# Start phase of the first layer: conditioning broadcast kept in PSUM, late PSUM pool opening, forced issue order and a new matmul order

A Trainium2 kernel in Tile, reviewed for correctness before it was run.

## The reference

~~~python
import math
import jax, jax.numpy as jnp
from jax import lax
import numpy as np
D_MODEL = 1024
BATCH = 1
SEQ = 512
DEPTH = 2
HEAD_DIM = 64
D_MIX = D_MODEL
N_MIXERS = 4
N_GROUP_HEADS = D_MIX // (N_MIXERS * HEAD_DIM)
QB = 128
NEG = -1e30
TINY = 1e-30
BIG = 1e9
RMS_EPS = 1e-6
SWA_HEADS = N_GROUP_HEADS
SWA_KV_HEADS = 2
SWA_WINDOW = 128
MLA_HEADS = N_GROUP_HEADS
MLA_Q_RANK = 3 * D_MODEL // 16
MLA_KV_RANK = D_MODEL // 8
MLA_NOPE = 64
MLA_ROPE = 32
MLA_V = 64
ROPE_THETA = 10000.0
NSA_HEADS = N_GROUP_HEADS
NSA_CMP_LEN = 32
NSA_CMP_STRIDE = 16
NSA_CMP_HIDDEN = 128
NSA_SEL_BLOCK = 64
NSA_TOPN = 16
NSA_WINDOW = 512
NSA_N_BRANCH = 3
MOBA_HEADS = N_GROUP_HEADS
MOBA_BLOCK = 256
MOBA_TOPK = 3
D_FF = 4 * D_MODEL
N_ALIBI = SWA_HEADS + NSA_HEADS + MOBA_HEADS
N_ADA = 6
SWA_COLS = (SWA_HEADS + 2 * SWA_KV_HEADS) * HEAD_DIM
MLA_COLS = MLA_Q_RANK + MLA_KV_RANK + MLA_ROPE
NSA_COLS = NSA_HEADS * HEAD_DIM + 2 * NSA_N_BRANCH * HEAD_DIM + NSA_N_BRANCH * NSA_HEADS
MOBA_COLS = 3 * MOBA_HEADS * HEAD_DIM
D_IN = SWA_COLS + MLA_COLS + NSA_COLS + MOBA_COLS
kernel_name = 'hybrid_parallel_heads_swa_mla_nsa_moba'
def alibi_slopes():
    s = np.array([2.0 ** (-8.0 * (i + 1) / N_ALIBI) for i in range(N_ALIBI)], np.float32)
    return jnp.asarray(s[0::3]), jnp.asarray(s[1::3]), jnp.asarray(s[2::3])
def split_last(a, sizes):
    offs = np.cumsum([0] + list(sizes))
    return [a[..., int(offs[i]):int(offs[i + 1])] for i in range(len(sizes))]
def heads(t, n):
    B, S, W = t.shape
    return t.reshape(B, S, n, W // n).transpose(0, 2, 1, 3)
def merge_heads(t):
    B, H, S, d = t.shape
    return t.transpose(0, 2, 1, 3).reshape(B, S, H * d)
def unblock(o):
    nq, B, H, qb, d = o.shape
    return o.transpose(1, 2, 0, 3, 4).reshape(B, H, nq * qb, d)
def rmsnorm(x, g):
    xf = x.astype(jnp.float32)
    y = xf * lax.rsqrt(jnp.mean(xf * xf, axis=-1, keepdims=True) + RMS_EPS)
    return (y * g.astype(jnp.float32)).astype(x.dtype)
def rope(x, pos):
    half = x.shape[-1] // 2
    freqs = ROPE_THETA ** (-jnp.arange(half, dtype=jnp.float32) / half)
    ang = pos[:, None] * freqs[None, :]
    cos, sin = jnp.cos(ang), jnp.sin(ang)
    x1 = x[..., :half].astype(jnp.float32)
    x2 = x[..., half:].astype(jnp.float32)
    return jnp.concatenate([x1 * cos - x2 * sin, x1 * sin + x2 * cos], axis=-1).astype(x.dtype)
def masked_softmax(s, mask, sink=None):
    s = jnp.where(mask, s.astype(jnp.float32), NEG)
    m = jnp.max(s, axis=-1, keepdims=True)
    if sink is not None:
        m = jnp.maximum(m, sink)
    e = jnp.where(mask, jnp.exp(s - m), 0.0)
    den = jnp.sum(e, axis=-1, keepdims=True)
    if sink is not None:
        den = den + jnp.exp(sink - m)
    return e / jnp.maximum(den, TINY)
def banded_attention(q, k, v, window, slopes, sink=None):
    B, KVH, G, S, d = q.shape
    nq = S // QB
    nb = window // QB
    kw = (nb + 1) * QB
    def band(t):
        tb = t.reshape(B, KVH, nq, QB, d)
        tp = jnp.pad(tb, ((0, 0), (0, 0), (nb, 0), (0, 0), (0, 0)))
        return jnp.concatenate([tp[:, :, i:i + nq] for i in range(nb + 1)], axis=3)
    kb, vb = band(k), band(v)
    qb = q.reshape(B, KVH, G, nq, QB, d)
    s = jnp.einsum('bkgnqd,bknsd->bkgnqs', qb, kb) * (d ** -0.5)
    dist = nb * QB + jnp.arange(QB)[:, None] - jnp.arange(kw)[None, :]
    key_pos = (jnp.arange(nq)[:, None] - nb) * QB + jnp.arange(kw)[None, :]
    mask = ((dist >= 0) & (dist < window))[None, :, :] & (key_pos >= 0)[:, None, :]
    bias = -slopes.astype(jnp.float32)[:, :, None, None, None] * dist
    sink_b = None if sink is None else sink.astype(jnp.float32)[None, :, :, None, None, None]
    p = masked_softmax(s.astype(jnp.float32) + bias, mask, sink_b).astype(v.dtype)
    o = jnp.einsum('bkgnqs,bknsd->bkgnqd', p, vb)
    return o.reshape(B, KVH * G, S, d)
def causal_attention_blocks(q, k, v, scale):
    B, H, S, dq = q.shape
    nq = S // QB
    qb = q.reshape(B, H, nq, QB, dq).transpose(2, 0, 1, 3, 4)
    kpos = jnp.arange(S)
    def one(args):
        qi, n = args
        tq = n * QB + jnp.arange(QB)
        s = jnp.einsum('bhqd,bhsd->bhqs', qi, k) * scale
        p = masked_softmax(s, kpos[None, :] <= tq[:, None]).astype(v.dtype)
        return jnp.einsum('bhqs,bhsd->bhqd', p, v)
    return unblock(lax.map(one, (qb, jnp.arange(nq))))
def swa_mixer(z, sinks, slopes):
    G = SWA_HEADS // SWA_KV_HEADS
    q, k, v = split_last(z, [SWA_HEADS * HEAD_DIM, SWA_KV_HEADS * HEAD_DIM, SWA_KV_HEADS * HEAD_DIM])
    q = heads(q, SWA_HEADS)
    B, _, S, d = q.shape
    q = q.reshape(B, SWA_KV_HEADS, G, S, d)
    o = banded_attention(q, heads(k, SWA_KV_HEADS), heads(v, SWA_KV_HEADS), SWA_WINDOW,
                         slopes.reshape(SWA_KV_HEADS, G), sinks.reshape(SWA_KV_HEADS, G))
    return merge_heads(o)
def mla_mixer(z, q_norm_g, kv_norm_g, w_uq, w_ukv):
    cq, ckv, k_pe = split_last(z, [MLA_Q_RANK, MLA_KV_RANK, MLA_ROPE])
    B, S, _ = z.shape
    pos = jnp.arange(S, dtype=jnp.float32)
    q = heads(rmsnorm(cq, q_norm_g) @ w_uq, MLA_HEADS)
    kv = heads(rmsnorm(ckv, kv_norm_g) @ w_ukv, MLA_HEADS)
    q = jnp.concatenate([q[..., :MLA_NOPE], rope(q[..., MLA_NOPE:], pos)], axis=-1)
    k_pe = jnp.broadcast_to(rope(k_pe, pos)[:, None], (B, MLA_HEADS, S, MLA_ROPE))
    k = jnp.concatenate([kv[..., :MLA_NOPE], k_pe], axis=-1)
    v = kv[..., MLA_NOPE:]
    o = causal_attention_blocks(q, k, v, (MLA_NOPE + MLA_ROPE) ** -0.5)
    return merge_heads(o)
def nsa_mixer(z, slopes, pos_k, pos_v, ck_w1, ck_w2, cv_w1, cv_w2):
    d, H = HEAD_DIM, NSA_HEADS
    q, kc, vc, ks, vs, kw, vw, gl = split_last(z, [H * d, d, d, d, d, d, d, NSA_N_BRANCH * H])
    B, S, _ = z.shape
    q = heads(q, H)
    scale = d ** -0.5
    ratio = NSA_CMP_LEN // NSA_CMP_STRIDE
    n_cmp = S // NSA_CMP_STRIDE - ratio + 1
    def compress(t, pos_emb, w1, w2):
        ch = t.reshape(B, S // NSA_CMP_STRIDE, NSA_CMP_STRIDE, d)
        blk = jnp.concatenate([ch[:, i:i + n_cmp] for i in range(ratio)], axis=2) + pos_emb
        return jax.nn.gelu(blk.reshape(B, n_cmp, NSA_CMP_LEN * d) @ w1) @ w2
    k_cmp = compress(kc, pos_k, ck_w1, ck_w2)
    v_cmp = compress(vc, pos_v, cv_w1, cv_w2)
    cmp_end = jnp.arange(n_cmp) * NSA_CMP_STRIDE + NSA_CMP_LEN - 1
    n_sel = S // NSA_SEL_BLOCK
    topn = min(NSA_TOPN, n_sel)
    sel_ratio = NSA_SEL_BLOCK // NSA_CMP_STRIDE
    n_off = sel_ratio + ratio - 1
    k_sel = ks.reshape(B, n_sel, NSA_SEL_BLOCK, d)
    v_sel = vs.reshape(B, n_sel, NSA_SEL_BLOCK, d)
    nq = S // QB
    qb = q.reshape(B, H, nq, QB, d).transpose(2, 0, 1, 3, 4)
    m = slopes.astype(jnp.float32)[None, :, None, None]
    blk_ids = jnp.arange(n_sel)
    bi = jnp.arange(B)[:, None, None]
    nk = topn * NSA_SEL_BLOCK
    def one(args):
        qi, n = args
        tq = n * QB + jnp.arange(QB)
        dist_c = tq[:, None] - cmp_end[None, :]
        s_c = jnp.einsum('bhqd,bcd->bhqc', qi, k_cmp) * scale
        p_c = masked_softmax(s_c.astype(jnp.float32) - m * dist_c, dist_c >= 0)
        o_c = jnp.einsum('bhqc,bcd->bhqd', p_c.astype(v_cmp.dtype), v_cmp)
        pp = jnp.pad(p_c.sum(axis=1), ((0, 0), (0, 0), (ratio - 1, sel_ratio)))
        imp = sum(pp[..., o::sel_ratio][..., :n_sel] for o in range(n_off))
        cur = tq // NSA_SEL_BLOCK
        cand = blk_ids[None, :] <= cur[:, None]
        forced = (blk_ids[None, :] == 0) | (blk_ids[None, :] == cur[:, None]) | (blk_ids[None, :] == cur[:, None] - 1)
        imp = jnp.where(cand, jnp.where(forced, BIG, imp), NEG)
        _, idx = lax.top_k(imp, topn)
        valid = jnp.take_along_axis(jnp.broadcast_to(cand, imp.shape), idx, axis=-1)
        kg = k_sel[bi, idx].reshape(B, QB, nk, d)
        vg = v_sel[bi, idx].reshape(B, QB, nk, d)
        key_pos = (idx[..., None] * NSA_SEL_BLOCK + jnp.arange(NSA_SEL_BLOCK)).reshape(B, QB, nk)
        dist_s = tq[None, :, None] - key_pos
        mask_s = (jnp.repeat(valid, NSA_SEL_BLOCK, axis=-1) & (dist_s >= 0))[:, None]
        s_s = jnp.einsum('bhqd,bqkd->bhqk', qi, kg) * scale
        p_s = masked_softmax(s_s.astype(jnp.float32) - m * dist_s[:, None], mask_s)
        o_s = jnp.einsum('bhqk,bqkd->bhqd', p_s.astype(vg.dtype), vg)
        return o_c, o_s
    o_c, o_s = lax.map(one, (qb, jnp.arange(nq)))
    o_c, o_s = unblock(o_c), unblock(o_s)
    o_w = banded_attention(q[:, None], heads(kw, 1), heads(vw, 1), NSA_WINDOW, slopes[None, :], None)
    g = jax.nn.sigmoid(gl.astype(jnp.float32)).reshape(B, S, NSA_N_BRANCH, H).transpose(0, 3, 1, 2).astype(q.dtype)
    o = g[..., 0:1] * o_c + g[..., 1:2] * o_s + g[..., 2:3] * o_w
    return merge_heads(o)
def moba_mixer(z, slopes):
    d, H = HEAD_DIM, MOBA_HEADS
    q, k, v = [heads(t, H) for t in split_last(z, [H * d] * 3)]
    B, _, S, _ = q.shape
    scale = d ** -0.5
    n_blk = -(-S // MOBA_BLOCK)
    pad = n_blk * MOBA_BLOCK - S
    kp = jnp.pad(k, ((0, 0), (0, 0), (0, pad), (0, 0)))
    vp = jnp.pad(v, ((0, 0), (0, 0), (0, pad), (0, 0)))
    k_blk = kp.reshape(B, H, n_blk, MOBA_BLOCK, d)
    v_blk = vp.reshape(B, H, n_blk, MOBA_BLOCK, d)
    k_mean = jnp.mean(k_blk, axis=3)
    topk = min(MOBA_TOPK, n_blk)
    nq = S // QB
    qb = q.reshape(B, H, nq, QB, d).transpose(2, 0, 1, 3, 4)
    m = slopes.astype(jnp.float32)[None, :, None, None]
    bi = jnp.arange(B)[:, None, None, None]
    hi = jnp.arange(H)[None, :, None, None]
    blk_ids = jnp.arange(n_blk)
    ng = topk * MOBA_BLOCK
    def one(args):
        qi, n = args
        tq = n * QB + jnp.arange(QB)
        cur = (n * QB) // MOBA_BLOCK
        gate = jnp.einsum('bhqd,bhjd->bhqj', qi, k_mean).astype(jnp.float32)
        gate = jnp.where(blk_ids < cur, gate, NEG)
        _, idx = lax.top_k(gate, topk)
        valid = idx < cur
        kg = k_blk[bi, hi, idx].reshape(B, H, QB, ng, d)
        vg = v_blk[bi, hi, idx].reshape(B, H, QB, ng, d)
        key_pos = (idx[..., None] * MOBA_BLOCK + jnp.arange(MOBA_BLOCK)).reshape(B, H, QB, ng)
        s_g = jnp.einsum('bhqd,bhqkd->bhqk', qi, kg) * scale - m * (tq[:, None] - key_pos)
        mask_g = jnp.repeat(valid, MOBA_BLOCK, axis=-1)
        start = cur * MOBA_BLOCK
        k_own = lax.dynamic_slice_in_dim(kp, start, MOBA_BLOCK, axis=2)
        v_own = lax.dynamic_slice_in_dim(vp, start, MOBA_BLOCK, axis=2)
        dist_own = tq[:, None] - (start + jnp.arange(MOBA_BLOCK))[None, :]
        s_o = jnp.einsum('bhqd,bhsd->bhqs', qi, k_own) * scale - m * dist_own
        mask_o = jnp.broadcast_to(dist_own >= 0, s_o.shape)
        p = masked_softmax(jnp.concatenate([s_g, s_o], axis=-1),
                           jnp.concatenate([mask_g, mask_o], axis=-1)).astype(v.dtype)
        return (jnp.einsum('bhqk,bhqkd->bhqd', p[..., :ng], vg)
                + jnp.einsum('bhqs,bhsd->bhqd', p[..., ng:], v_own))
    return merge_heads(unblock(lax.map(one, (qb, jnp.arange(nq)))))
def setup_inputs(seed: int = 0) -> dict:
    key = jax.random.key(seed)
    ks = jax.random.split(key, 24)
    f32 = jnp.float32
    def nrm(k, shape, s):
        return jax.random.normal(k, shape, f32) * s
    return {
        'x': nrm(ks[0], (BATCH, SEQ, D_MODEL), 1.0),
        'c': nrm(ks[1], (BATCH, D_MODEL), 1.0),
        'norm_mix_g': 1.0 + nrm(ks[2], (DEPTH, D_MODEL), 0.02),
        'norm_mlp_g': 1.0 + nrm(ks[3], (DEPTH, D_MODEL), 0.02),
        'w_ada': nrm(ks[4], (DEPTH, D_MODEL, N_ADA * D_MODEL), 0.5 * D_MODEL ** -0.5),
        'b_ada': nrm(ks[5], (DEPTH, N_ADA * D_MODEL), 0.01),
        'w_in': nrm(ks[6], (DEPTH, D_MODEL, D_IN), D_MODEL ** -0.5),
        'w_out': nrm(ks[7], (DEPTH, D_MIX, D_MODEL), D_MIX ** -0.5),
        'swa_sinks': nrm(ks[8], (DEPTH, SWA_HEADS), 1.0),
        'mla_q_norm_g': 1.0 + nrm(ks[9], (DEPTH, MLA_Q_RANK), 0.02),
        'mla_kv_norm_g': 1.0 + nrm(ks[10], (DEPTH, MLA_KV_RANK), 0.02),
        'mla_w_uq': nrm(ks[11], (DEPTH, MLA_Q_RANK, MLA_HEADS * (MLA_NOPE + MLA_ROPE)), MLA_Q_RANK ** -0.5),
        'mla_w_ukv': nrm(ks[12], (DEPTH, MLA_KV_RANK, MLA_HEADS * (MLA_NOPE + MLA_V)), MLA_KV_RANK ** -0.5),
        'nsa_cmp_pos_k': nrm(ks[13], (DEPTH, NSA_CMP_LEN, HEAD_DIM), 0.02),
        'nsa_cmp_pos_v': nrm(ks[14], (DEPTH, NSA_CMP_LEN, HEAD_DIM), 0.02),
        'nsa_cmp_k_w1': nrm(ks[15], (DEPTH, NSA_CMP_LEN * HEAD_DIM, NSA_CMP_HIDDEN), (NSA_CMP_LEN * HEAD_DIM) ** -0.5),
        'nsa_cmp_k_w2': nrm(ks[16], (DEPTH, NSA_CMP_HIDDEN, HEAD_DIM), NSA_CMP_HIDDEN ** -0.5),
        'nsa_cmp_v_w1': nrm(ks[17], (DEPTH, NSA_CMP_LEN * HEAD_DIM, NSA_CMP_HIDDEN), (NSA_CMP_LEN * HEAD_DIM) ** -0.5),
        'nsa_cmp_v_w2': nrm(ks[18], (DEPTH, NSA_CMP_HIDDEN, HEAD_DIM), NSA_CMP_HIDDEN ** -0.5),
        'w_up': nrm(ks[19], (DEPTH, D_MODEL, D_FF), D_MODEL ** -0.5),
        'w_down': nrm(ks[20], (DEPTH, D_FF, D_MODEL), D_FF ** -0.5),
        'final_norm_g': 1.0 + nrm(ks[21], (D_MODEL,), 0.02),
    }
def reference(x, c, norm_mix_g, norm_mlp_g, w_ada, b_ada, w_in, w_out, swa_sinks,
              mla_q_norm_g, mla_kv_norm_g, mla_w_uq, mla_w_ukv,
              nsa_cmp_pos_k, nsa_cmp_pos_v, nsa_cmp_k_w1, nsa_cmp_k_w2, nsa_cmp_v_w1, nsa_cmp_v_w2,
              w_up, w_down, final_norm_g):
    slopes_a, slopes_c, slopes_d = alibi_slopes()
    c_act = jax.nn.silu(c)
    for l in range(DEPTH):
        mod = c_act @ w_ada[l] + b_ada[l]
        sh1, sc1, g1, sh2, sc2, g2 = [t[:, None, :] for t in jnp.split(mod, N_ADA, axis=-1)]
        h = rmsnorm(x, norm_mix_g[l]) * (1.0 + sc1) + sh1
        z = h @ w_in[l]
        za, zb, zc, zd = split_last(z, [SWA_COLS, MLA_COLS, NSA_COLS, MOBA_COLS])
        o = jnp.concatenate([
            swa_mixer(za, swa_sinks[l], slopes_a),
            mla_mixer(zb, mla_q_norm_g[l], mla_kv_norm_g[l], mla_w_uq[l], mla_w_ukv[l]),
            nsa_mixer(zc, slopes_c, nsa_cmp_pos_k[l], nsa_cmp_pos_v[l],
                      nsa_cmp_k_w1[l], nsa_cmp_k_w2[l], nsa_cmp_v_w1[l], nsa_cmp_v_w2[l]),
            moba_mixer(zd, slopes_d),
        ], axis=-1)
        x = x + g1 * (o @ w_out[l])
        h = rmsnorm(x, norm_mlp_g[l]) * (1.0 + sc2) + sh2
        x = x + g2 * (jnp.square(jax.nn.relu(h @ w_up[l])) @ w_down[l])
    return rmsnorm(x, final_norm_g)
_drawn_inputs = setup_inputs
def setup_inputs(seed=0):
    import zlib
    import numpy as np
    out = dict(_drawn_inputs(seed))
    spreads = {}
    factors = {'norm_mix_g': 8.0,
     'norm_mlp_g': 4.666,
     'b_ada': 2.677,
     'swa_sinks': 64.0,
     'mla_q_norm_g': 8.0,
     'mla_kv_norm_g': 8.0,
     'nsa_cmp_pos_k': 8.0,
     'nsa_cmp_pos_v': 32.657,
     'nsa_cmp_k_w1': 4.766,
     'nsa_cmp_k_w2': 4.654,
     'final_norm_g': 7.556}
    for name, (base, spread) in spreads.items():
        noise = np.random.default_rng([zlib.crc32(name.encode()), seed]).standard_normal(out[name].shape)
        drawn = base * np.exp(spread * noise) if base else spread * noise
        out[name] = __import__('jax').numpy.asarray(drawn.astype(out[name].dtype))
    for name, factor in factors.items():
        out[name] = (out[name] * factor).astype(out[name].dtype)
    return out
~~~

## The kernel before

This version passed the check below.

Parts that the change does not touch are left out, as marked.

~~~python
import math
from contextlib import ExitStack
import numpy as np
import concourse.bass as bass
import concourse.tile as tile
from concourse import mybir
from concourse._compat import with_exitstack
F32 = mybir.dt.float32
F32R = mybir.dt.float32r
AF = mybir.ActivationFunctionType
ALU = mybir.AluOpType
AX = mybir.AxisListType
PSUM = bass.MemoryType.PSUM
P = 128
S = 512
D = 1024
KT = D // P
NADA = 1
AHEAD = (1, 3, 2, 1, 0, 0)
LAHEAD = (2, 3, 2, 1, 0, 0)
PRELOAD = 2
KG = 5
NSPLIT = 3
KPOOL = 5
NJ0 = 1
KD = 3
NSTART = 5
NOUT = (1, 1, 1, 1, 0, 0, 0, 0)
DEPTH = 2
NQ = S // P
NEG = -1e30
TINY = 1e-30
EPS = 1e-6
BIGPOS = 3.0e38
VL = 103
OFF_NMIX, OFF_NMLP, OFF_BADA, OFF_QG, OFF_KVG, OFF_POS, OFF_SINK = 0, 8, 16, 64, 66, 67, 99
OFF_FIN = DEPTH * VL
OFF_C = OFF_FIN + 8
NV = OFF_C + 8
MLA_SCALE = 96 ** -0.5
GELU_K = math.sqrt(2.0 / math.pi)
def wbytes_views(raw, k, n):
    return raw[:, 0 : k * n].rearrange("p (k n) -> p k n", k=k)
class Weights:
    def __init__(self, nc, raw_pool, hl_pool, load_ahead, split_ahead):
# ... lines 46 to 51 left out
        self.n_load = self.n_split = self.n_get = 0
    def add(self, ap, k, n, split=True, rows=P):
        self.src.append((ap, k, n, split, rows, self.pool_lo))
    def _load(self):
        i = self.n_load
        ap, k, n, split, rows, _ = self.src[i]
        raw = self.raw_pool.tile([P, 1024], F32, tag="raw", name=f"raw{i}")
        v = wbytes_views(raw, k, n)
        self.nc.sync.dma_start(v[0:rows], ap)
        self.raws[i] = v
        self.n_load += 1
    def _split(self):
# ... lines 64 to 66 left out
        ap, k, n, split, rows, pool_lo = self.src[i]
        raw = self.raws.pop(i)
        if split:
            pool, nb = self.other_pool.get(i, (self.hl_pool, None))
            hi = pool.tile([P, 1024], F32R, tag="whi", name=f"whi{i}", bufs=nb)
            lo = pool.tile([P, 1024], F32R, tag="wlo", name=f"wlo{i}", bufs=nb)
            vh, vl = wbytes_views(hi, k, n), wbytes_views(lo, k, n)
            self.nc.scalar.activation(vh[0:rows], raw[0:rows], AF.Copy)
            eng = self.nc.gpsimd if pool_lo else self.nc.vector
            eng.tensor_tensor(
                vl[0:rows], raw[0:rows], vh[0:rows].bitcast(F32), op=ALU.subtract
            )
            self.parts[i] = (vh, vl)
        else:
            self.parts[i] = (raw, None)
        self.n_split += 1
    def get(self):
        i = self.n_get
        self.n_get += 1
# ... lines 86 to 91 left out
def layer_stack(ctx: ExitStack, tc: tile.TileContext, a, out):
    nc = tc.nc
    cons = ctx.enter_context(tc.tile_pool(name="cons", bufs=1))
    rawp = ctx.enter_context(tc.tile_pool(name="rawp", bufs=4))
    hlp = ctx.enter_context(tc.tile_pool(name="hlp", bufs=4))
    hsp = ctx.enter_context(tc.tile_pool(name="hsp", bufs=16))
    smp = ctx.enter_context(tc.tile_pool(name="smp", bufs=2))
    wkp = ctx.enter_context(tc.tile_pool(name="wkp", bufs=2))
    psA = ctx.enter_context(tc.tile_pool(name="psA", bufs=3, space=PSUM))
    psS = ctx.enter_context(tc.tile_pool(name="psS", bufs=2, space=PSUM))
    psT = ctx.enter_context(tc.tile_pool(name="psT", bufs=2, space=PSUM))
    psO = ctx.enter_context(tc.tile_pool(name="psO", bufs=1, space=PSUM))
    def mmbank(name):
        return psA.tile([P, 512], F32, tag="mm", name=name)
    def tmp_tile(name):
        return wkp.tile([P, S], F32, tag="tmp", name=name, bufs=4)
    vecs = cons.tile([P, NV], F32, name="vecs")
    nc.sync.dma_start(vecs, a["vecs"])
    X = {}
    dram = ctx.enter_context(tc.tile_pool(name="dram", bufs=1, space=bass.MemoryType.DRAM))
    xsave = dram.tile([P, KT, S], F32, name="xsave")
    ident = cons.tile([P, P], F32, name="ident")
    ones = cons.tile([P, 1], F32, name="ones")
    nc.gpsimd.memset(ones, 1.0)
    ones64 = cons.tile([P, 1], F32, name="ones64")
    nc.gpsimd.memset(ones64, 0.0)
    nc.gpsimd.memset(ones64[0:64], 1.0)
    mhalf = cons.tile([P, 8], F32, name="mhalf")
    nc.gpsimd.memset(mhalf, -0.5)
    cs = cons.tile([P, S], F32, name="cs")
    maskL = cons.tile([P, S], F32, name="maskL")
    cbias = cons.tile([P, 16, 32], F32, name="cbias")
    cmask = cons.tile([P, 4, 32], F32, name="cmask")
    bmask = cons.tile([P, 4], F32, name="bmask")
    csum = cons.tile([P, 32], F32, name="csum")
    nc.sync.dma_start(ident, a["ident"])
    def load_consts():
        nc.sync.dma_start(cs, a["cs"])
# ... lines 130 to 134 left out
    cact = cons.tile([P, KT], F32, name="cact")
    cv = vecs[:, OFF_C : OFF_C + KT]
    ce = smp.tile([P, KT], F32, name="ce")
    nc.scalar.activation(ce, cv, AF.Exp, scale=-1.0)
    nc.vector.tensor_scalar_add(ce, ce, 1.0)
    nc.vector.reciprocal(ce, ce)
    nc.vector.tensor_tensor(cact, cv, ce, op=ALU.mult)
    cb = cons.tile([P, D], F32, name="cb")
    for half in range(2):
        ps = psA.tile([P, 512], F32, tag="mm", name="cbp")
        for j in range(4):
            k = 4 * half + j
            nc.tensor.matmul(
                ps[:, j * P : (j + 1) * P], cact[:, k : k + 1].to_broadcast([P, P]), ident,
                start=True, stop=True,
            )
        nc.vector.tensor_copy(cb[:, 512 * half : 512 * half + 512], ps)
    mod = [cons.tile([P, 6, KT], F32, name=f"mod{l}") for l in range(DEPTH)]
    W = Weights(nc, rawp, hlp, 3, 3)
    def ada_cols(w, l, part, m):
        off = l * VL + OFF_BADA + 8 * part + m
        nc.vector.tensor_tensor_reduce(
            out=w, in0=w, in1=cb, scale=1.0, scalar=vecs[:, off : off + 1],
            op0=ALU.mult, op1=ALU.add, accum_out=mod[l][:, part, m : m + 1],
        )
    def ada_start(pool, m):
        raw = pool.tile([P, 2, 1024], F32, tag="ada0", name="ada0", bufs=4)
        for part in (1, 0):
            nc.sync.dma_start(raw[:, part, :], a["wadaP"][m, :, part, :])
            ada_cols(raw[:, part, :], 0, part, m)
    ada_todo = [(0, part, m) for part in (2, 4, 3, 5) for m in range(KT)]
    ada_todo += [(1, part, m) for part in (1, 0, 2, 4, 3, 5) for m in range(KT)]
    ada_state = {"i": 0, "pool": None}
    last = {}
    def ada_step(n=1, after=None):
        for _ in range(n):
# ... lines 171 to 173 left out
            if ada_state["pool"] is None:
                raw = rawp.tile([P, 1024], F32, tag="raw", name="adaw")
            else:
                raw = ada_state["pool"].tile([P, 1024], F32, tag="adaw", name="adaw", bufs=2)
            nc.sync.dma_start(raw, a["wadaD"][i])
            if after is None:
                ada_cols(raw, *ada_todo[i])
            else:
                with tc.issue_after(after.ins):
                    ada_cols(raw, *ada_todo[i])
            ada_state["i"] += 1
    H2 = S // 2
    def cols(half):
        return slice(0, S) if half is None else slice(half * H2, half * H2 + H2)
    class Sums:
        def __init__(self):
            self.acc = wkp.tile([P, S], F32, tag="sqacc", name="sqacc", bufs=1)
            self.done = set()
        def add(self, k, half=None):
            for hv in (0, 1) if half is None else (half,):
                first = hv not in self.done
                self.done.add(hv)
            c = cols(half)
            if first:
                nc.scalar.activation(self.acc[:, c], X["x"][:, k, c], AF.Square)
            else:
                sq = tmp_tile("sq")
                nc.scalar.activation(sq[:, c], X["x"][:, k, c], AF.Square)
                nc.vector.tensor_tensor(self.acc[:, c], self.acc[:, c], sq[:, c], op=ALU.add)
    def rstd_cols(ps, n, scale_cols):
        v = smp.tile([P, 8], F32, tag="rsv", name="rsv")
        for c0, c1, sc in scale_cols:
            nc.vector.tensor_scalar(
                v[:, c0:c1], ps[:, c0:c1], sc, EPS, op0=ALU.mult, op1=ALU.add
            )
        r = smp.tile([P, 8], F32, tag="rs", name="rs")
        nc.gpsimd.tensor_tensor(r[:, 0:n], v[:, 0:n], mhalf[:, 0:n], op=ALU.pow)
        return r
    def bcast_cols(ps, r, c0, n):
        for j in range(n):
            nc.tensor.matmul(
                ps[:, j * P : (j + 1) * P],
                r[:, c0 + j : c0 + j + 1].to_broadcast([P, P]), ident,
                start=True, stop=True,
            )
    def sbank(name):
        return psS.tile([P, 512], F32, tag="sc", name=name)
    def norm_bcast(sums, half):
        ps = sbank("rsb")
        for j in range(2):
            js = slice(half * H2 + j * P, half * H2 + (j + 1) * P)
            nc.tensor.matmul(ps[:, 256 + j : 257 + j], sums.acc[:, js], ones, start=True, stop=True)
        r = rstd_cols(ps[:, 256:258], 2, [(0, 2, 1.0 / D)])
        bcast_cols(ps, r, 0, 2)
        return ps[:, 0:H2]
    def norm_cols(l, goff, psc):
        gs = smp.tile([P, KT], F32, tag="gs", name="gs")
        nc.vector.scalar_tensor_tensor(
            gs, mod[l][:, psc, :], 1.0, vecs[:, l * VL + goff : l * VL + goff + KT],
            op0=ALU.add, op1=ALU.mult,
        )
        return gs
    def norm_tile(hh, k, c, rsb, gk, shk):
        t = tmp_tile("ht")
        nc.vector.scalar_tensor_tensor(t[:, c], X["x"][:, k, c], gk, rsb, op0=ALU.mult, op1=ALU.mult)
        hi, lo = hh[k]
        nc.scalar.activation(hi[:, c], t[:, c], AF.Identity, bias=shk)
# ... lines 241 to 243 left out
    def h_tiles(pool, tag, bufs):
        return [
            tuple(pool.tile([P, S], F32R, tag=tag, name=f"h{x}", bufs=bufs) for x in ("hi", "lo"))
            for _ in range(KT)
        ]
    class Norm:
        def __init__(self, sums, l, goff, psh, psc, pool, tag, bufs):
            self.sums, self.l, self.psh = sums, l, psh
            self.mk = lambda: h_tiles(pool, tag, bufs)
            self.gs = lambda: norm_cols(l, goff, psc)
            self.hh = None
        def half(self, hv):
            rsb = norm_bcast(self.sums, hv)
            if self.hh is None:
                self.hh = self.mk()
                self.gcols = self.gs()
            for k in range(KT):
                norm_tile(
                    self.hh, k, cols(hv), rsb, self.gcols[:, k : k + 1],
                    mod[self.l][:, self.psh, k : k + 1],
                )
    def mm3(ps, w, h, k, first, last, c=slice(0, S)):
        wh, wl = w
        hh, hl = h
        nc.tensor.matmul(ps, wh[:, k, :], hh[:, c], start=first, stop=False)
        nc.tensor.matmul(ps, wh[:, k, :], hl[:, c], start=False, stop=False)
        nc.tensor.matmul(ps, wl[:, k, :], hh[:, c], start=False, stop=last)
    HEAD = 3
    def proj_head(hs, evacs, step=None):
        evacs, rest = evacs[:HEAD], evacs[HEAD:]
        ws = [W.get() for _ in evacs]
        pss = [mmbank("pj") for _ in evacs]
        for half in range(2):
            c = cols(half)
            for g in range(len(evacs)):
                for k in range(KT):
                    mm3(pss[g][:, c], ws[g], hs[k], k, k == 0, k == KT - 1, c)
        for g, f in enumerate(evacs):
            f(pss[g])
            if step is not None:
                step()
        proj_T(hs, rest, step)
    def proj_T(hs, evacs, step=None):
        for f in evacs:
            w = W.get()
            ps = mmbank("pj")
            for k in range(KT):
                mm3(ps, w, hs[k], k, k == 0, k == KT - 1)
            f(ps)
            if step is not None:
                step()
    def proj_x(ks, l, part, sums, norm, save=False):
        def update(ps, m, half):
            c = cols(half)
            last["dve"] = nc.vector.scalar_tensor_tensor(
                X["x"][:, m, c], ps, mod[l][:, part, m : m + 1], X["x"][:, m, c], op0=ALU.mult, op1=ALU.add
            )
            if sums is not None:
                sums.add(m, half)
            if save and (half is None or half == 1):
                nc.sync.dma_start(xsave[:, m, :], X["x"][:, m, :])
        n_full = KT if sums is None else KT - HEAD
        for m in range(n_full):
            w = W.get()
            ps = sbank("px") if part == 2 and m == 3 else mmbank("px")
            for i, k in enumerate(ks):
                mm3(ps, w, ks[k], k, i == 0, i == KT - 1)
            update(ps, m, None)
            if l == 0:
                ada_step(1 + m % 2 if part == 5 else NOUT[m], last["dve"])
        if sums is None:
            return
        ws = [W.get() for _ in range(HEAD)]
        for half in range(2):
            for g in range(HEAD):
                ps = mmbank("px")[:, 0:H2]
                for i, k in enumerate(ks):
                    mm3(ps, ws[g], ks[k], k, i == 0, i == KT - 1, cols(half))
                update(ps, n_full + g, half)
            norm(half)
    def split(hi, lo, src, scale=None):
        nc.scalar.activation(hi, src, AF.Copy)
        last["dve"] = nc.vector.tensor_tensor(lo, src, hi.bitcast(F32), op=ALU.subtract)
    def attention_layer(l, n1, finish):
        vb = l * VL
        W.pool_lo = True
        wT = a["winT"]
        for i in (5, 3, 4, 9, 8, 6)[:NSTART] if l == 0 else (5, 3, 4, 9):
            W.add(wT[l, i], KT, P)
        for k0, k1 in ((0, 3), (3, 6), (6, 8)):
# ... lines 334 to 348 left out
        with ExitStack() as es:
            mp = es.enter_context(tc.tile_pool(name=f"mp{l}", bufs=1))
            if l == 0:
                with tc.tile_pool(name="start", bufs=1) as pool:
                    hs, pss = start(pool, NSTART)
            else:
                hs = n1.hh
            qp = es.enter_context(tc.tile_pool(name=f"qp{l}", bufs=1))
            sp = es.enter_context(tc.tile_pool(name=f"sp{l}", bufs=2))
            o_tiles = [None] * 8
            def otile(i):
                if o_tiles[i] is None:
                    o_tiles[i] = mp.tile([P, S], F32, tag="o", name=f"o{i}", bufs=4)
                return o_tiles[i]
            def cw1_tile(kv, g):
                t = qp.tile([P, 8, P], F32, tag="bias", name="cw1", bufs=2)
                nc.sync.dma_start(t, a["cw1"][l, kv, :, 8 * g : 8 * g + 8, :])
                return t
            def bias_tile(name, h0, n=2, w=512):
                t = qp.tile([P, n, w], F32, tag="bias", name=name, bufs=2)
                nc.sync.dma_start(t, a[name][:, h0 : h0 + n, :])
                return t
            def q_evac(dst, i):
                def f(ps):
                    for h in range(2):
                        q = qp.tile([P, S], F32R, tag="Q", name="q", bufs=6)
# ... lines 375 to 381 left out
            def k_evac(dst, i):
                def f(ps):
                    for h in range(2):
                        kh = qp.tile([P, S], F32R, tag="KH", name="kh", bufs=6)
# ... lines 386 to 388 left out
                        if i == 0:
                            kl = qp.tile([P, S], F32R, tag="KL", name="kl", bufs=4)
                        else:
                            kl = mp.tile([P, S], F32R, tag="m", name="kl", bufs=8)
# ... lines 393 to 396 left out
            def v_evac(v, j, ps, nh):
# ... lines 398 to 401 left out
                )
            def proj_N(ncols, step, evac, js_=range(NQ), ws=None, bank=mmbank):
                if ws is None:
                    ws = [W.get() for _ in range(-(-KT // step))]
# ... lines 406 to 430 left out
            def softmax(scores, widths, biases, scale, init, post):
                nm = smp.tile([P, 4], F32, tag="nm", name="nm", bufs=4)
                den = smp.tile([P, 4], F32, tag="den", name="den", bufs=4)
                rc = smp.tile([P, 4], F32, tag="rc", name="rc", bufs=4)
                es_ = []
                for n in range(NQ):
                    w = widths[n]
                    ps = psS.tile([P, 512], F32, tag="sc", name="sc")
                    scores(n, ps[:, 0:w])
                    e = sp.tile([P, w], F32, tag=f"e{n}", name=f"e{n}")
# ... lines 441 to 458 left out
                    else:
                        snk = post[1]
                        se = smp.tile([P, 1], F32, tag="se", name="se", bufs=4)
# ... lines 462 to 468 left out
            def pv(po, vsrc, p, banks, first, last):
                prods = []
                for bi, bank in enumerate(banks):
                    pt = psT.tile([P, 512], F32, tag="pt", name="pt")
# ... lines 473 to 483 left out
                    ph = sp.tile([P, wide], F32R, tag=f"ph{wide}", name=f"ph{bi}")[:, 0:c]
                    pl = sp.tile([P, wide], F32R, tag=f"pl{wide}", name=f"pl{bi}")[:, 0:c]
# ... lines 486 to 509 left out
            def o_done(i):
                hi = hsp.tile([P, S], F32R, tag="hs", name=f"ohi{i}")
                lo = hsp.tile([P, S], F32R, tag="hs", name=f"olo{i}")
# ... lines 513 to 517 left out
            cq = [
                (
                    mp.tile([P, S], F32R, tag="m", name=f"cqh{i}", bufs=8),
                    mp.tile([P, S], F32R, tag="m", name=f"cql{i}", bufs=8),
# ... lines 522 to 524 left out
            def cq_evac(i, rows):
                def f(ps):
                    g = vecs[0:rows, vb + OFF_QG + i : vb + OFF_QG + i + 1]
                    hi, lo = cq[i]
                    csq.append(mp.tile([P, S], F32, tag="o", name="csq", bufs=4))
# ... lines 530 to 542 left out
            def ckv_evac(ps):
                g = vecs[:, vb + OFF_KVG : vb + OFF_KVG + 1]
                kvq.append(mp.tile([P, S], F32, tag="o", name="kvq", bufs=4))
                ckvg.append(mp.tile([P, S], F32, tag="o", name="ckvg", bufs=4))
# ... lines 547 to 550 left out
            def kcvc_evac(ps):
                for kv in range(2):
                    cB.append(mp.tile([P, 16, 32], F32, tag="m", name="cB", bufs=8))
# ... lines 554 to 575 left out
            VA = qp.tile([P, NQ, 4, 2, 64], F32R, tag="VA", name="VA")
            gates = qp.tile([P, NQ, 12], F32, tag="gates", name="gates")
# ... lines 578 to 580 left out
            def obank(name):
                return psO.tile([P, 512], F32, tag="po", name=name)
# ... lines 583 to 593 left out
            qsc = qp.tile([P, 4], F32, tag="qsc", name="qsc")
# ... lines 595 to 599 left out
            ckh = mp.tile([P, S], F32R, tag="m", name="ckh", bufs=8)
            ckl = mp.tile([P, S], F32R, tag="m", name="ckl", bufs=8)
# ... lines 602 to 611 left out
            VM = qp.tile([P, NQ, 4, 2, 64], F32R, tag="VB", name="VM")
# ... lines 613 to 621 left out
            def mla_k(pair):
# ... lines 623 to 627 left out
                for hh in range(2):
                    h = 2 * pair + hh
                    kh = qp.tile([P, S], F32R, tag="KH", name="mkh", bufs=6)
                    kl = qp.tile([P, S], F32R, tag="KL", name="mkl", bufs=4)
# ... lines 632 to 637 left out
            def mla_q(h):
# ... lines 639 to 651 left out
                qh = qp.tile([P, S], F32R, tag="Q", name="mqh", bufs=6)
                ql = qp.tile([P, S], F32R, tag="Q", name="mql", bufs=6)
                split(qh[0:96], ql[0:96], f[0:96])
                mlaq[h] = (qh, ql)
            def mla_head(h):
# ... lines 657 to 665 left out
                def tail():
                    po = psO.tile([P, 512], F32, tag="po", name="po")
# ... lines 668 to 683 left out
            cw2 = qp.tile([P, 192], F32, tag="cw2", name="cw2")
# ... lines 685 to 708 left out
            hx = qp.tile([P, 2, 31], F32, tag="hx", name="hx")
            hu = qp.tile([P, 2, 31], F32, tag="hu", name="hu")
# ... lines 711 to 718 left out
            grep = qp.tile([P, 4, 32], F32, tag="grep", name="grep")
# ... lines 720 to 727 left out
            for part in range(2):
                t = mp.tile([P, S], F32R, tag="m", name="kc", bufs=8)
# ... lines 730 to 744 left out
            vc = mp.tile([P, 4, 2, 64], F32R, tag="m", name="vc", bufs=8)
            split(vc[:, :, 0, :], vc[:, :, 1, :], vcf)
            biasN = [bias_tile("biasN", 0), bias_tile("biasN", 2)]
            cst = psS.tile([P, 512], F32, tag="sc", name="csc")
# ... lines 749 to 756 left out
            cps2 = psT.tile([P, 512], F32, tag="pt", name="cps2")
# ... lines 758 to 762 left out
            cm = smp.tile([P, 16], F32, tag="cm", name="cm")
# ... lines 764 to 771 left out
            cd = smp.tile([P, 16], F32, tag="cd", name="cd")
# ... lines 773 to 780 left out
            pct = psT.tile([P, 512], F32, tag="pt", name="pct")
# ... lines 782 to 786 left out
            pch = mp.tile([P, S], F32R, tag="m", name="pch", bufs=8)
            pcl = mp.tile([P, S], F32R, tag="m", name="pcl", bufs=8)
            split(pch, pcl, pct)
            mla_head(3)
            ada_step(1, last["dve"])
            mq, mk, sq_, sk = {}, {}, {}, {}
            biasM, biasS = [], []
# ... lines 794 to 797 left out
            def proj_VB():
                VB.append(qp.tile([P, NQ, 4, 2, 64], F32R, tag="VB", name="VB"))
                proj_N(256, 4, lambda j, ps: v_evac(VB[0], j, ps, 4))
            VB = []
            for f in (k_evac(mk, 0), k_evac(mk, 1), q_evac(mq, 0), q_evac(mq, 1)):
                fills.append(lambda f=f: proj_T(hs, [f]))
            fills.append(proj_VB)
            fills += [lambda: None] * 3
            for f in (k_evac(sk, 0), q_evac(sq_, 0), q_evac(sq_, 1)):
                fills.append(lambda f=f: proj_T(hs, [f]))
            for h in range(4):
                pos_ = {}
                for br in range(2):
                    kh, kl = nk[br]
                    def scores(n, ps, kh=kh, kl=kl, h=h):
                        w = P * (n + 1)
                        qs = slice(n * P, n * P + P)
                        nc.tensor.matmul(ps, nq[h][:, qs], kh[:, 0:w], start=True, stop=False)
                        nc.tensor.matmul(ps, nq[h][:, qs], kl[:, 0:w], start=False, stop=True)
                    gcol = 4 * (br + 1) + h
                    p = softmax(
# ... lines 819 to 822 left out
                    def tail(h=h, br=br, p=p, pos_=pos_):
                        if br == 0:
                            pos_["po"] = psO.tile([P, 512], F32, tag="po", name="po")
# ... lines 826 to 830 left out
                        if br == 1:
                            nc.tensor.matmul(po, vc[:, h, :, :], pcl, start=False, stop=False)
                            nc.tensor.matmul(po, vc[:, h, :, :], pch, start=False, stop=True)
                            o_evac(po, 2, h)
                            if h % 2:
                                o_done(4 + h // 2)
                    pending.append(tail)
                    fill()
                    ada_step(1, last["dve"])
                if h % 2:
                    biasM.append(bias_tile("biasM", h - 1))
            for h in range(4):
                kh, kl = mk[h]
                def scores(n, ps, kh=kh, kl=kl, h=h):
                    w = P * (n + 1)
                    qs = slice(n * P, n * P + P)
                    nc.tensor.matmul(ps, mq[h][:, qs], kh[:, 0:w], start=True, stop=False)
                    nc.tensor.matmul(ps, mq[h][:, qs], kl[:, 0:w], start=False, stop=True)
                p = softmax(scores, causal_w, rel(biasM[h // 2][:, h % 2, :]), -1.0, BIGPOS, None)
                flush()
                def tail(h=h, p=p):
                    po = psO.tile([P, 512], F32, tag="po", name="po")
                    pv(po, lambda j: VB[0][:, j, h, :, :], p, causal_banks, True, True)
                    o_evac(po, 3, h)
                    if h % 2:
                        o_done(6 + h // 2)
                pending.append(tail)
                fill()
                ada_step(1, last["dve"])
                if h == 1:
                    biasS.append(bias_tile("biasS", 0, 4, 256))
            nsink = smp.tile([P, 4], F32, tag="nsink", name="nsink")
            sinks = vecs[:, vb + OFF_SINK : vb + OFF_SINK + 4]
            nc.vector.tensor_scalar_mul(nsink, sinks, -1.0)
            swa_banks = [
# ... lines 866 to 868 left out
            for h in range(4):
# ... lines 870 to 872 left out
                def scores(n, ps, q=q, kh=kh, kl=kl):
                    k0 = P * max(n - 1, 0)
                    k1 = P * (n + 1)
                    qs = slice(n * P, n * P + P)
                    nc.tensor.matmul(ps, q[:, qs], kh[:, k0:k1], start=True, stop=False)
                    nc.tensor.matmul(ps, q[:, qs], kl[:, k0:k1], start=False, stop=True)
                bs = [biasS[0][:, h, 128:256]] + [biasS[0][:, h, :]] * 3
                p = softmax(
# ... lines 881 to 884 left out
                def tail(h=h, p=p, g=g):
                    po = psO.tile([P, 512], F32, tag="po", name="po")
                    pv(po, lambda j: VA[:, j, g, :, :], p, swa_banks, True, True)
                    o_evac(po, 0, h)
                    if h % 2:
                        o_done(h // 2)
                pending.append(tail)
            flush()
            while ada_state["i"] < 24 - sum(NOUT) and l == 0:
                ada_step(1)
            finish({k: osplit[k] for k in (2, 3, 4, 5, 6, 7, 0, 1)})
    def mlp_layer(l, ap_, hs, sums, norm):
        if True:
            W.pool_lo = True
            acts = {}
            order = []
            for c in range(4):
                order.append(("up", c))
                if c:
                    order.append(("down", c - 1))
            order.append(("down", 3))
            for kind, c in order:
                for m in range(8):
                    W.add(a["wup"][l, 8 * c + m] if kind == "up" else a["wdown"][l, c, m], KT, P)
            def up_evac(c, m):
                def f(ps):
                    r = ap_.tile([P, S], F32, tag="r", name="r", bufs=2)
                    t = ap_.tile([P, S], F32, tag="t", name="t", bufs=2)
                    if c % 2:
                        hi, lo = (
                            ap_.tile([P, S], F32R, tag="act", name=f"a{x}", bufs=16) for x in range(2)
                        )
                    else:
                        hi, lo = (hsp.tile([P, S], F32R, tag="hs", name=f"a{x}") for x in range(2))
                    nc.scalar.activation(r, ps, AF.Relu)
                    nc.vector.scalar_tensor_tensor(t, ps, 0.0, r, op0=ALU.max, op1=ALU.mult)
                    split(hi, lo, t)
                    acts[c, m] = (hi, lo)
                return f
            for kind, c in order:
                if kind == "up":
                    proj = proj_head if c == 0 else proj_T
                    proj(hs, [up_evac(c, m) for m in range(8)], lambda: ada_step(int(l == 0 and c > 0), last["dve"]))
                else:
                    ks = {k: acts[c, k] for k in range(KT)}
                    proj_x(ks, l, 5, sums if c == 3 else None, norm, c == 3 and l + 1 < DEPTH)
    def start(pool, n):
        X["x"] = pool.tile([P, KT, S], F32, name="x0")
        sums = Sums()
        for k in range(0, KT, 2):
            nc.sync.dma_start(X["x"][:, k : k + 2, :], a["xT"][:, k : k + 2, :])
        for _ in range(PRELOAD):
            W._load()
        for k in range(KT):
            sums.add(k)
        rsb = psO.tile([P, 512], F32, tag="po", name="rsb0")
        ps = sbank("nsum")
        for j in range(NQ):
            nc.tensor.matmul(
                ps[:, j : j + 1], sums.acc[:, j * P : (j + 1) * P], ones, start=True, stop=True
            )
        r = rstd_cols(ps, NQ, [(0, NQ, 1.0 / D)])
        bcast_cols(rsb, r, 0, NQ)
        hs = h_tiles(hsp, "hs", 16)
        pss = [mmbank("pj") for _ in range(min(n, 3))]
        pss += [psT.tile([P, 512], F32, tag="pt", name="pj") for _ in range(min(n, 5) - 3)]
        pss += [sbank("pj") for _ in range(n - 5)]
        W.other_pool.update({i: (pool, 4) for i in range(4)})
        ws = []
        gs = smp.tile([P, KT], F32, tag="gs", name="gs")
        for k in range(KT):
            ada_start(pool, k)
            if k < n:
                W.split_ahead, W.load_ahead = AHEAD[k], LAHEAD[k]
                ws.append(W.get())
            nc.vector.scalar_tensor_tensor(
                gs[:, k : k + 1], mod[0][:, 1, k : k + 1], 1.0, vecs[:, OFF_NMIX + k : OFF_NMIX + k + 1],
                op0=ALU.add, op1=ALU.mult,
            )
            t = tmp_tile("ht")
            hi, lo = hs[k]
            last["dve"] = nc.vector.scalar_tensor_tensor(
                t, X["x"][:, k, :], gs[:, k : k + 1], rsb, op0=ALU.mult, op1=ALU.mult
            )
            nc.scalar.activation(hi, t, AF.Identity, bias=mod[0][:, 0, k : k + 1])
            if k < KPOOL:
                nc.scalar.activation(t, t, AF.Identity, bias=mod[0][:, 0, k : k + 1])
                nc.gpsimd.tensor_tensor(lo, t, hi.bitcast(F32), op=ALU.subtract)
            else:
                last["dve"] = nc.vector.scalar_tensor_tensor(
                    lo, t, mod[0][:, 0, k : k + 1], hi.bitcast(F32), op0=ALU.add, op1=ALU.subtract
                )
        W.split_ahead, W.load_ahead = 3, 3
        while W.n_split < n + NSPLIT:
            W._split()
        load_consts()
        for _ in range(NADA):
            i = ada_state["i"]
            raw = pool.tile([P, 2, 1024], F32, tag="ada0", name="ada0", bufs=4)
            nc.sync.dma_start(raw, a["wadaD"][i : i + 2].rearrange("t p r -> p t r"))
            with tc.issue_after(last["dve"].ins):
                for j in range(2):
                    ada_cols(raw[:, j, :], *ada_todo[i + j])
            ada_state["i"] += 2
        for k in range(KG):
            for g in range(n):
                nc.tensor.matmul(pss[g], ws[g][0][:, k, :], hs[k][0], start=k == 0, stop=False)
            for g in range(n):
                nc.tensor.matmul(pss[g], ws[g][0][:, k, :], hs[k][1], start=False, stop=False)
            for j in [k] if k >= KD else range(KD) if k == KD - 1 else []:
                for g in range(n):
                    nc.tensor.matmul(pss[g], ws[g][1][:, j, :], hs[j][0], start=False, stop=False)
        for g in range(n):
            for k in range(KG, KT):
                mm3(pss[g], ws[g], hs[k], k, False, k == KT - 1)
        return hs, pss
    def final_half(sums, hv):
        rsb = norm_bcast(sums, hv)
        c = cols(hv)
        for k0 in range(0, KT, 2):
            y = tmp_tile("y").rearrange("p (k t) -> p k t", k=2)
            for k in (k0, k0 + 1):
                nc.vector.scalar_tensor_tensor(
                    y[:, k - k0, :], X["x"][:, k, c], vecs[:, OFF_FIN + k : OFF_FIN + k + 1], rsb,
                    op0=ALU.mult, op1=ALU.mult,
                )
            nc.sync.dma_start(out[:, k0 : k0 + 2, c], y)
    n1 = None
    for l in range(DEPTH):
# ... lines 1014 to 1017 left out
        with tc.tile_pool(name=f"mlp{l}", bufs=1) as ap_:
            X["x"] = ap_.tile([P, KT, S], F32, name="x")
            for k in range(0, KT, 2):
                src = a["xT"] if l == 0 else xsave
                nc.sync.dma_start(X["x"][:, k : k + 2, :], src[:, k : k + 2, :])
            ada_state["pool"] = ap_
            sums = Sums()
            n2 = Norm(sums, l, OFF_NMLP, 3, 4, ap_, "h2", 16)
            proj_x(box["ks"], l, 2, sums, n2.half)
            sums = Sums()
            if l + 1 < DEPTH:
                n1 = Norm(sums, l + 1, OFF_NMIX, 0, 1, hsp, "hs", 16)
                norm = n1.half
            else:
                norm = lambda hv, sums=sums: final_half(sums, hv)
            mlp_layer(l, ap_, n2.hh, sums, norm)
            ada_state["pool"] = None
def _shape_constants():
    f = np.float32
# ... lines 1037 to 1043 left out
    c = {}
    c["ident"] = np.eye(P, dtype=f)
    c["biasS"] = np.stack([table(256, s, 0, 128) for s in swa], 1)
    c["biasN"] = np.stack([table(512, s, 0, 512) for s in nsa], 1)
# ... lines 1048 to 1055 left out
    c["cs"] = cs
    cb = np.full((P, 4, 4, 32), NEG, f)
    cmk = np.zeros((P, 4, 32), f)
    for n in range(4):
        dist = (n * P + q) - (np.arange(31)[None, :] * 16 + 31)
        for h in range(4):
            cb[:, n, h, :31] = np.where(dist >= 0, -(nsa[h] * dist.astype(f)), f(NEG))
        cmk[:, n, :31] = dist >= 0
    c["cbias"] = cb.reshape(P, 16, 32)
    c["cmask"] = cmk
    c["csum"] = (np.arange(P)[:, None] % 32 == np.arange(32)[None, :]).astype(f)
# ... lines 1067 to 1070 left out
def _layout(i):
# ... lines 1072 to 1091 left out
    v[:, OFF_C : OFF_C + 8] = cols(i["c"][0])
    a["vecs"] = v
    wa = i["w_ada"].transpose(0, 2, 1).reshape(DEPTH, 6, KT, P, D)
    a["wadaP"] = wa[0, 0:2].transpose(1, 2, 0, 3)
# ... lines 1096 to 1110 left out
    def mk(wt):
        L, K, M = wt.shape
# ... lines 1113 to 1126 left out
def kernel(**inputs):
# ... lines 1128 to 1131 left out
    aps = {
        k: nc.dram_tensor(f"in_{k}", t.shape, F32, kind="ExternalInput").ap() for k, t in arrays.items()
    }
    out = nc.dram_tensor("out_t", (P, KT, S), F32, kind="ExternalOutput").ap()
    with tile.TileContext(nc) as tc:
        layer_stack(tc, aps, out)
    r = _run(nc, [{f"in_{k}": t for k, t in arrays.items()}], core_ids=[0])
# ... lines 1139 to 1141 left out
~~~

## The change

The change shortens the first layer's start-up. The broadcast of the conditioning vector stays in two PSUM banks while the first modulation columns are reduced against it, and is copied to SBUF only afterwards. Those banks then become the score pool. Squares for the first norm go through PSUM, and issue-order edges keep the power step and the modulation reductions ahead of less urgent work on their engines. The first projections run hi/hi, hi/lo and lo/hi products in a skewed order, so the PE can start as soon as each piece is ready.

~~~diff
--- before.py
+++ after.py
@@ -18,13 +18,11 @@
 NADA = 1
 AHEAD = (1, 3, 2, 1, 0, 0)
 LAHEAD = (2, 3, 2, 1, 0, 0)
 PRELOAD = 2
-KG = 5
 NSPLIT = 3
 KPOOL = 5
 NJ0 = 1
-KD = 3
 NSTART = 5
 NOUT = (1, 1, 1, 1, 0, 0, 0, 0)
 DEPTH = 2
 NQ = S // P
@@ -97,11 +95,11 @@
     hsp = ctx.enter_context(tc.tile_pool(name="hsp", bufs=16))
     smp = ctx.enter_context(tc.tile_pool(name="smp", bufs=2))
     wkp = ctx.enter_context(tc.tile_pool(name="wkp", bufs=2))
     psA = ctx.enter_context(tc.tile_pool(name="psA", bufs=3, space=PSUM))
-    psS = ctx.enter_context(tc.tile_pool(name="psS", bufs=2, space=PSUM))
     psT = ctx.enter_context(tc.tile_pool(name="psT", bufs=2, space=PSUM))
     psO = ctx.enter_context(tc.tile_pool(name="psO", bufs=1, space=PSUM))
+    psS = None
     def mmbank(name):
         return psA.tile([P, 512], F32, tag="mm", name=name)
     def tmp_tile(name):
         return wkp.tile([P, S], F32, tag="tmp", name=name, bufs=4)
@@ -139,30 +137,21 @@
     nc.vector.tensor_scalar_add(ce, ce, 1.0)
     nc.vector.reciprocal(ce, ce)
     nc.vector.tensor_tensor(cact, cv, ce, op=ALU.mult)
     cb = cons.tile([P, D], F32, name="cb")
-    for half in range(2):
-        ps = psA.tile([P, 512], F32, tag="mm", name="cbp")
-        for j in range(4):
-            k = 4 * half + j
-            nc.tensor.matmul(
-                ps[:, j * P : (j + 1) * P], cact[:, k : k + 1].to_broadcast([P, P]), ident,
-                start=True, stop=True,
-            )
-        nc.vector.tensor_copy(cb[:, 512 * half : 512 * half + 512], ps)
     mod = [cons.tile([P, 6, KT], F32, name=f"mod{l}") for l in range(DEPTH)]
     W = Weights(nc, rawp, hlp, 3, 3)
-    def ada_cols(w, l, part, m):
+    def ada_cols(w, l, part, m, cv=cb):
         off = l * VL + OFF_BADA + 8 * part + m
-        nc.vector.tensor_tensor_reduce(
-            out=w, in0=w, in1=cb, scale=1.0, scalar=vecs[:, off : off + 1],
+        last["ada"] = nc.vector.tensor_tensor_reduce(
+            out=w, in0=cv, in1=w, scale=1.0, scalar=vecs[:, off : off + 1],
             op0=ALU.mult, op1=ALU.add, accum_out=mod[l][:, part, m : m + 1],
         )
-    def ada_start(pool, m):
+    def ada_start(pool, m, cv):
         raw = pool.tile([P, 2, 1024], F32, tag="ada0", name="ada0", bufs=4)
         for part in (1, 0):
             nc.sync.dma_start(raw[:, part, :], a["wadaP"][m, :, part, :])
-            ada_cols(raw[:, part, :], 0, part, m)
+            ada_cols(raw[:, part, :], 0, part, m, cv)
     ada_todo = [(0, part, m) for part in (2, 4, 3, 5) for m in range(KT)]
     ada_todo += [(1, part, m) for part in (1, 0, 2, 4, 3, 5) for m in range(KT)]
     ada_state = {"i": 0, "pool": None}
     last = {}
@@ -206,9 +195,9 @@
             nc.vector.tensor_scalar(
                 v[:, c0:c1], ps[:, c0:c1], sc, EPS, op0=ALU.mult, op1=ALU.add
             )
         r = smp.tile([P, 8], F32, tag="rs", name="rs")
-        nc.gpsimd.tensor_tensor(r[:, 0:n], v[:, 0:n], mhalf[:, 0:n], op=ALU.pow)
+        last["pow"] = nc.gpsimd.tensor_tensor(r[:, 0:n], v[:, 0:n], mhalf[:, 0:n], op=ALU.pow)
         return r
     def bcast_cols(ps, r, c0, n):
         for j in range(n):
             nc.tensor.matmul(
@@ -928,45 +917,58 @@
                 else:
                     ks = {k: acts[c, k] for k in range(KT)}
                     proj_x(ks, l, 5, sums if c == 3 else None, norm, c == 3 and l + 1 < DEPTH)
     def start(pool, n):
+        nonlocal psS
         X["x"] = pool.tile([P, KT, S], F32, name="x0")
-        sums = Sums()
         for k in range(0, KT, 2):
             nc.sync.dma_start(X["x"][:, k : k + 2, :], a["xT"][:, k : k + 2, :])
         for _ in range(PRELOAD):
             W._load()
+        cps = ctx.enter_context(ExitStack())
+        psC = cps.enter_context(tc.tile_pool(name="psC", bufs=1, space=PSUM))
+        cbP = psC.tile([P, D], F32, name="cbP")
         for k in range(KT):
-            sums.add(k)
+            nc.tensor.matmul(
+                cbP[:, k * P : (k + 1) * P], cact[:, k : k + 1].to_broadcast([P, P]), ident,
+                start=True, stop=True,
+            )
+        acc = wkp.tile([P, S], F32, tag="sqacc", name="sqacc", bufs=1)
+        nc.scalar.activation(acc, X["x"][:, 0, :], AF.Square)
+        for k in range(1, KT):
+            sq = mmbank("sq")
+            nc.scalar.activation(sq, X["x"][:, k, :], AF.Square)
+            nc.vector.tensor_tensor(acc, acc, sq, op=ALU.add)
         rsb = psO.tile([P, 512], F32, tag="po", name="rsb0")
-        ps = sbank("nsum")
+        ps = psT.tile([P, 512], F32, tag="pt", name="nsum")
         for j in range(NQ):
             nc.tensor.matmul(
-                ps[:, j : j + 1], sums.acc[:, j * P : (j + 1) * P], ones, start=True, stop=True
+                ps[:, j : j + 1], acc[:, j * P : (j + 1) * P], ones, start=True, stop=True
             )
         r = rstd_cols(ps, NQ, [(0, NQ, 1.0 / D)])
         bcast_cols(rsb, r, 0, NQ)
         hs = h_tiles(hsp, "hs", 16)
         pss = [mmbank("pj") for _ in range(min(n, 3))]
         pss += [psT.tile([P, 512], F32, tag="pt", name="pj") for _ in range(min(n, 5) - 3)]
-        pss += [sbank("pj") for _ in range(n - 5)]
         W.other_pool.update({i: (pool, 4) for i in range(4)})
         ws = []
         gs = smp.tile([P, KT], F32, tag="gs", name="gs")
         for k in range(KT):
-            ada_start(pool, k)
+            ada_start(pool, k, cbP)
             if k < n:
                 W.split_ahead, W.load_ahead = AHEAD[k], LAHEAD[k]
-                ws.append(W.get())
+                with tc.issue_after(last["pow"].ins):
+                    ws.append(W.get())
             nc.vector.scalar_tensor_tensor(
                 gs[:, k : k + 1], mod[0][:, 1, k : k + 1], 1.0, vecs[:, OFF_NMIX + k : OFF_NMIX + k + 1],
                 op0=ALU.add, op1=ALU.mult,
             )
             t = tmp_tile("ht")
             hi, lo = hs[k]
-            last["dve"] = nc.vector.scalar_tensor_tensor(
-                t, X["x"][:, k, :], gs[:, k : k + 1], rsb, op0=ALU.mult, op1=ALU.mult
-            )
+            with tc.issue_after(last["ada"].ins):
+                last["dve"] = nc.vector.scalar_tensor_tensor(
+                    t, X["x"][:, k, :], gs[:, k : k + 1], rsb, op0=ALU.mult, op1=ALU.mult
+                )
             nc.scalar.activation(hi, t, AF.Identity, bias=mod[0][:, 0, k : k + 1])
             if k < KPOOL:
                 nc.scalar.activation(t, t, AF.Identity, bias=mod[0][:, 0, k : k + 1])
                 nc.gpsimd.tensor_tensor(lo, t, hi.bitcast(F32), op=ALU.subtract)
@@ -977,27 +979,35 @@
         W.split_ahead, W.load_ahead = 3, 3
         while W.n_split < n + NSPLIT:
             W._split()
         load_consts()
+        nc.scalar.activation(cb, cbP, AF.Copy)
+        cps.close()
+        psS = ctx.enter_context(tc.tile_pool(name="psS", bufs=2, space=PSUM))
         for _ in range(NADA):
             i = ada_state["i"]
             raw = pool.tile([P, 2, 1024], F32, tag="ada0", name="ada0", bufs=4)
             nc.sync.dma_start(raw, a["wadaD"][i : i + 2].rearrange("t p r -> p t r"))
             with tc.issue_after(last["dve"].ins):
                 for j in range(2):
                     ada_cols(raw[:, j, :], *ada_todo[i + j])
             ada_state["i"] += 2
-        for k in range(KG):
-            for g in range(n):
-                nc.tensor.matmul(pss[g], ws[g][0][:, k, :], hs[k][0], start=k == 0, stop=False)
-            for g in range(n):
-                nc.tensor.matmul(pss[g], ws[g][0][:, k, :], hs[k][1], start=False, stop=False)
-            for j in [k] if k >= KD else range(KD) if k == KD - 1 else []:
-                for g in range(n):
-                    nc.tensor.matmul(pss[g], ws[g][1][:, j, :], hs[j][0], start=False, stop=False)
+        def part(g, w, k, h):
+            nc.tensor.matmul(
+                pss[g], ws[g][w][:, k, :], hs[k][h], start=(k + w + h == 0),
+                stop=(k == KT - 1 and w == 1),
+            )
+        for k in range(KT - 1):
+            for w, j, h in ((0, k, 0), (0, k - 1, 1), (1, k - 2, 0)):
+                if j >= 0:
+                    for g in range(n):
+                        part(g, w, j, h)
+        k = KT - 1
         for g in range(n):
-            for k in range(KG, KT):
-                mm3(pss[g], ws[g], hs[k], k, False, k == KT - 1)
+            for w, j, h in (
+                (0, k - 1, 1), (1, k - 2, 0), (1, k - 1, 0), (0, k, 0), (0, k, 1), (1, k, 0)
+            ):
+                part(g, w, j, h)
         return hs, pss
     def final_half(sums, hv):
         rsb = norm_bcast(sums, hv)
         c = cols(hv)
~~~

## The check

The check is the build for the chip, then a run in the instruction-level simulator with its race detector on. The run must end, and the outputs must be finite and agree with the reference within bounds. The ways it can end:

A. it passes
B. a data race: two accesses to the same memory (SBUF, PSUM or DRAM) that nothing orders, a PSUM bank conflict among them
C. a semaphore race: a wait that different increments can meet, or an increment or clear that is not ordered with a wait and can change what the wait sees
D. deadlock or hang: instructions wait on each other for ever, whether the build finds the cycle, the simulator stops, or the run times out
E. NaN or inf turns up in an output or on the way
F. wrong values: finite, but they differ from the reference by more than the check allows
G. a read of memory that was never written or still holds another tile's data, or an access out of bounds
H. the build refuses the kernel: no space, an operand or instruction that the hardware rules do not allow, or a check of the builder such as low-precision accumulation
I. the chip stops the program with an error

## The review, before the run

**PSUM space.** At the top, `psA` takes 3 banks, `psT` 2 and `psO` 1. In `start`, `cbP` is `[P, 1024]` fp32, which is 4 KiB or two banks, so the total is 8. `cps.close()` frees those two before `psS` opens with `bufs=2`, so the total is 8 again.

**Pool nesting.** `psS` is entered on `ctx` while the SBUF pools `mp0` and `start` are open, and those close before it. Within PSUM the order stays last-in first-out: `psC` is the newest PSUM pool when closed, and `psS` is the newest when `ctx` unwinds. This is safe if pool stacks are kept per memory space. It deserves the least trust, because no line shown proves it.

**Use of `psS` while it is `None`.** `nsum` moved to `psT`, the `sbank("pj")` line is gone, and the sums no longer need `sbank`. `nonlocal psS` binds the variable that `sbank` and `softmax` read when called. Every visible use comes after `start` returns.

**`cbP`.** Eight matmuls write 128 columns each, four per bank, so none crosses a bank. Each has `start=True, stop=True` and nothing accumulates, so clearing written-bits does no harm. All 1024 columns are written before a read. Readers are the 16 `ada_cols` on VectorE, then `nc.scalar.activation(cb, cbP, AF.Copy)`. A ScalarE read against a VectorE read of one bank can collide, but both name the same tile, and Tile serialises same-bank pairs. The first `psS` tile waits for `cbP` to be released. None of its readers needs a `psS` tile, so there is no cycle.

**`cb`.** It is now written only by that copy. The `NADA` reductions and every later `ada_step` use the default `cv=cb`, traced after the copy, and the read-after-write is tracked.

**Operands.** `in0=cv, in1=w` gives one PSUM input and one SBUF input, inside the limit the Trainium skill states in "PSUM — Partial Sum Buffer". The in-place output still matches an input element for element. ScalarE writes `sq` in fp32, a legal PSUM write width. `tensor_tensor(acc, acc, sq)` has one PSUM input.

**Slots.** Seven `sq` tiles rotate through three `mm` slots, and each is freed by its add. The three `pj` tiles follow in code order. On tag `pt` the order is `nsum`, `pj`, `pj` over two slots. The third waits for `rstd_cols` to read `nsum`, which precedes the projection matmuls. `acc` uses the single `sqacc` slot, and the next `Sums()` comes much later.

**Issue edges.** `last["pow"]` is set by `rstd_cols` before the loop. Only the Pool `lo` subtractions in `W.get()` gain that edge. The power step needs X, `acc` and `nsum`, none of which waits for a weight split or raw slot. `last["ada"]` is set in the same trip before `t`. Both instructions are on VectorE, and the reductions need only their DMA, `vecs` and `cbP`. No cycle appears.

**Matmul terms, KT = 8.**
- hi/hi: k 0–6 in the loop, 7 in the tail.
- hi/lo: 0–5 in the loop, 6 and 7 in the tail.
- lo/hi: 0–4 in the loop, 5, 6 and 7 in the tail.

That is 24 products per group, each once. `start` is true only for `k + w + h == 0`, the first product issued in each bank. `stop` is true only for (w=1, k=7), the last. Each of the five groups owns a bank, so interleaving over `g` cannot clear another's bits.

**Numerics.** Only fp32 summation order changes. The NSA selection takes all 8 blocks and MoBA's top-k takes both of its blocks, so rounding cannot drop a selected block.

**Names.** `KG` and `KD` have no remaining visible use. `last` is created after `ada_cols` is defined but before it is called.

Chances: A 83, B 4, C 1, D 3, E 1, F 2, G 2, H 4, I 0.

Forecast: A

## The result

The version passed the check. It also gave the right result on a Trainium2 chip.

## Why

The version passed the check and gave the right result on the chip. No variant with a part left out is shown, so each slip below was not run.

**PSUM space.** Besides `psC` and `psS`, the pools `psA`, `psT` and `psO` hold 3 + 2 + 1 = 6 banks. `cbP = psC.tile([P, D], F32, name="cbP")` is 4 KiB per partition, so two banks, which makes eight. `cps.close()` precedes `psS = ctx.enter_context(tc.tile_pool(name="psS", bufs=2, space=PSUM))`, so the two pools never count together. Opening `psS` first would ask for ten banks.

**Reuse of those two banks.** `cbP` is written by eight matmuls. It is read by 16 reductions, eight trips of two parts, and by `nc.scalar.activation(cb, cbP, AF.Copy)`. A first write to a `psS` tile must wait until all of these readers are done. None of them needs a `psS` tile, so the wait can end.

**Who uses `psS`.** It is `None` until `start` binds it through `nonlocal`. The start phase avoids it: `nsum` comes from `psT`, the squares from `mmbank`, and the line with `sbank("pj")` is gone. A leftover `sbank` call before the binding would have stopped the build in Python.

**`cb`.** Its only writer is now the ScalarE copy. The default `cv=cb` is used from the `NADA` loop on, which stands after the copy. Had the eight start trips kept the default, they would have read memory never written.

**Slots.** Tag `pt` has two slots for `nsum` and two `pj` tiles. The second `pj` takes a slot that `nsum` gives back once `rstd_cols` has read it. Tag `mm` passes seven squares through three slots, each freed by its add into `acc`; only then come the three `pj` tiles.

**Issue edges.** In code order, the `X["x"]` loads, the squares, `nsum` and the power step stand before the loop that calls `W.get()`. The edge on `last["pow"]` holds back only instructions on the Pool engine, and the power step needs nothing they produce. The edge on `last["ada"]` puts `t` behind the second reduction of its own trip, and that needs its DMA, `vecs` and `cbP`, not `t`. Had the power step had to wait for one of those held Pool subtractions, the edge would have closed a cycle.

**Matmul order.** With KT = 8, the loop issues hi/hi for 0–6, hi/lo for 0–5 and lo/hi for 0–4. The tail adds hi/hi 7, hi/lo 6 and 7, and lo/hi 5, 6 and 7. That is 24 products per group, each once. `start=(k + w + h == 0)` holds for the first product only, and `stop=(k == KT - 1 and w == 1)` for the last only. Testing `k == 0` alone for `start` would have set it again on the later products with `k = 0` and discarded earlier sums in the bank.

**Numerics.** The products are the same, and only their order of summation differs. In the reference, `topn` is min(16, 8) = 8 and `topk` is min(3, 2) = 2. Every block is taken, so a rounding change cannot drop one.

**Not settled.** `psS` is entered on `ctx` while the SBUF pools `mp0` and `start` are open and outlives them. The pass shows that the builder accepts this, but no line printed gives its rule. Parts of `Weights` are left out above, so the Pool path of `W.get()` is read from `_split` and `W.pool_lo = True`. No timing is shown, so whether the start phase became faster is open.

## On a chip

Per the Trainium skill's "PSUM — Partial Sum Buffer", two engines on one PSUM bank and quadrant at once raise an error and can spoil data, so the ordering of the ScalarE copy of `cbP` against the VectorE reductions matters on silicon; the result reported from the chip was right. That was one reported result, and a simulator pass does not prove how the new issue order behaves on silicon.

## The review in hindsight

The forecast was right. Three counts decided it: eight PSUM banks both before `cps.close()` and once `psS` is open, 24 products per group with one `start` and one `stop`, and the readers of `cbP` checked for any need of a `psS` tile.

The issue edges were closed the proper way too, by asking whether the power step or the reductions need anything that the held instructions produce.

One place stayed conditional: "This is safe if pool stacks are kept per memory space." The review said plainly that no printed line proves it. The passing build settles it for this nesting, not in general.

## What to carry to other kernels

When a PSUM pool is opened late in banks that another pool gave back, add up the banks at every moment, and check that no reader of the old tile needs a tile of the new pool. When a matmul order is skewed, list every product by index, and check that within each accumulation group `start` falls on the first product issued and on no later one, because a later one over the same output discards the sums so far. Check too that no other group's `start` lands in the same bank and quadrant while the group is open. For each forced issue edge, ask whether the instruction waited for needs anything that the held one produces or frees.
